# First step of the up projection: order of the TensorE stream for the two half-sequence passes

A Trainium2 kernel in Tile, reviewed for correctness before it was run.

## The reference

~~~python
import math
import jax, jax.numpy as jnp
from jax import lax
import numpy as np
D_MODEL = 1024
BATCH = 1
SEQ = 512
DEPTH = 1
GRID_W = 64
CTX_LEN = 256
EPS = 1e-6
N_MOD = 6
SSD_EXPAND = 2
D_SSD = SSD_EXPAND * D_MODEL
SSD_HEADDIM = 64
SSD_HEADS = D_SSD // SSD_HEADDIM
SSD_GROUPS = 4
SSD_HPG = SSD_HEADS // SSD_GROUPS
SSD_STATE = 128
SSD_CONV = 3
SSD_CHUNK = 128
D_BC = SSD_GROUPS * SSD_STATE
D_XBC = D_SSD + 2 * D_BC
DT_MIN = 1e-3
DT_MAX = 1e-1
ATT_HEADS = 16
ATT_KV_HEADS = 4
ATT_GROUP = ATT_HEADS // ATT_KV_HEADS
ATT_HEADDIM = 64
WINDOW = 128
ATT_BLOCK = 128
D_Q = ATT_HEADS * ATT_HEADDIM
D_KV = ATT_KV_HEADS * ATT_HEADDIM
ROPE_BASE = 10000.0
D_FF = 2816
FFN_CONV = 3
N_BRANCH = 2
Z0 = 0
XBC0 = Z0 + D_SSD
DT0 = XBC0 + D_XBC
Q0 = DT0 + 2 * SSD_HEADS
K0 = Q0 + D_Q
V0 = K0 + D_KV
G0 = V0 + D_KV
D_IN = G0 + N_BRANCH * D_MODEL
kernel_name = 'hybrid_ssd_swa_convffn_dit_block'
def rmsnorm(x, g):
    x32 = x.astype(jnp.float32)
    y = x32 * lax.rsqrt(jnp.mean(x32 * x32, axis=-1, keepdims=True) + EPS)
    return (y * g.astype(jnp.float32)).astype(x.dtype)
def modulate(x, g, shift, scale):
    return rmsnorm(x, g) * (1 + scale) + shift
def dwconv_centred(x, w, b):
    K, C = w.shape
    y = lax.conv_general_dilated(x, w[:, None, :].astype(x.dtype), window_strides=(1,),
                                 padding=[(K // 2, K // 2)],
                                 dimension_numbers=('NWC', 'WIO', 'NWC'),
                                 feature_group_count=C)
    return y + b.astype(x.dtype)
def segsum(a):
    T = a.shape[-1]
    cs = jnp.cumsum(a, axis=-1)
    diff = cs[..., :, None] - cs[..., None, :]
    return jnp.where(jnp.tril(jnp.ones((T, T), dtype=bool)), diff, -jnp.inf)
def ssd_scan(xs, la, bm, cm, h0, with_output):
    f32 = jnp.float32
    Bsz, L, G, R, P = xs.shape
    N = bm.shape[-1]
    T = SSD_CHUNK
    nc = L // T
    xc = xs.astype(f32).reshape(Bsz, nc, T, G, R, P)
    bc = bm.astype(f32).reshape(Bsz, nc, T, G, N)
    cc = cm.astype(f32).reshape(Bsz, nc, T, G, N)
    ac = la.astype(f32).reshape(Bsz, nc, T, G, R).transpose(0, 3, 4, 1, 2)
    cs = jnp.cumsum(ac, axis=-1)
    decay_to_end = jnp.exp(cs[..., -1:] - cs)
    states = jnp.einsum('bcsgn,bgrcs,bcsgrp->bcgrpn', bc, decay_to_end, xc)
    if h0 is None:
        h0 = jnp.zeros((Bsz, G, R, P, N), f32)
    states = jnp.concatenate([h0[:, None].astype(f32), states], axis=1)
    chunk_decay = jnp.exp(segsum(jnp.pad(cs[..., -1], ((0, 0), (0, 0), (0, 0), (1, 0)))))
    states = jnp.einsum('bgrzc,bcgrpn->bzgrpn', chunk_decay, states)
    final = states[:, -1]
    if not with_output:
        return None, final
    cb = jnp.einsum('bclgn,bcsgn->bgcls', cc, bc)
    scores = cb[:, :, None] * jnp.exp(segsum(ac))
    y_diag = jnp.einsum('bgrcls,bcsgrp->bclgrp', scores, xc)
    y_off = jnp.einsum('bclgn,bcgrpn,bgrcl->bclgrp', cc, states[:, :-1], jnp.exp(cs))
    return (y_diag + y_off).reshape(Bsz, L, G, R, P).astype(xs.dtype), final
def ssd_prepare(xbc_raw, dt_raw, conv_w, conv_b, dt_bias, a_log):
    xbc = jax.nn.silu(dwconv_centred(xbc_raw, conv_w, conv_b))
    Bsz, L, _ = xbc.shape
    xs = xbc[..., :D_SSD].reshape(Bsz, L, SSD_GROUPS, SSD_HPG, SSD_HEADDIM)
    bm = xbc[..., D_SSD:D_SSD + D_BC].reshape(Bsz, L, SSD_GROUPS, SSD_STATE)
    cm = xbc[..., D_SSD + D_BC:].reshape(Bsz, L, SSD_GROUPS, SSD_STATE)
    dt = jax.nn.softplus(dt_raw.astype(jnp.float32).reshape(Bsz, L, 2, SSD_HEADS)
                         + dt_bias.astype(jnp.float32))
    la = dt * (-jnp.exp(a_log.astype(jnp.float32)))
    dt = dt.reshape(Bsz, L, 2, SSD_GROUPS, SSD_HPG)
    la = la.reshape(Bsz, L, 2, SSD_GROUPS, SSD_HPG)
    return xs, bm, cm, dt, la
def ssd_bidir(xs, bm, cm, dt, la, h0f, h0b, with_output):
    xf = xs * dt[:, :, 0, :, :, None].astype(xs.dtype)
    xb = xs * dt[:, :, 1, :, :, None].astype(xs.dtype)
    yf, hf = ssd_scan(xf, la[:, :, 0], bm, cm, h0f, with_output)
    yb, hb = ssd_scan(jnp.flip(xb, axis=1), jnp.flip(la[:, :, 1], axis=1), jnp.flip(bm, axis=1),
                      jnp.flip(cm, axis=1), h0b, with_output)
    y = yf + jnp.flip(yb, axis=1) if with_output else None
    return y, hf, hb
def ssd_output(y, xs, z, d_skip, g):
    Bsz, L = y.shape[:2]
    y = y + d_skip.reshape(SSD_GROUPS, SSD_HPG, 1).astype(y.dtype) * xs
    return rmsnorm(y.reshape(Bsz, L, D_SSD) * jax.nn.silu(z), g)
def axial_rope(t, row, col):
    half = ATT_HEADDIM // 2
    inv = ROPE_BASE ** (-jnp.arange(0, half, 2, dtype=jnp.float32) / half)
    def rot(u, pos):
        ang = pos.astype(jnp.float32)[:, None] * inv[None]
        cos = jnp.cos(ang)[None, :, None, :].astype(u.dtype)
        sin = jnp.sin(ang)[None, :, None, :].astype(u.dtype)
        u1, u2 = u[..., :half // 2], u[..., half // 2:]
        return jnp.concatenate([u1 * cos - u2 * sin, u2 * cos + u1 * sin], axis=-1)
    return jnp.concatenate([rot(t[..., :half], row), rot(t[..., half:], col)], axis=-1)
def window_ctx_attention(q, k, v, kc, vc, sink):
    Bsz, L, H, Dh = q.shape
    nb = L // ATT_BLOCK
    scale = Dh ** -0.5
    qb = q.reshape(Bsz, nb, ATT_BLOCK, ATT_KV_HEADS, ATT_GROUP, Dh)
    def band(t):
        tb = t.reshape(Bsz, nb, ATT_BLOCK, ATT_KV_HEADS, Dh)
        tp = jnp.pad(tb, ((0, 0), (1, 1), (0, 0), (0, 0), (0, 0)))
        return jnp.concatenate([tp[:, :-2], tp[:, 1:-1], tp[:, 2:]], axis=2)
    kb, vb = band(k), band(v)
    s_win = jnp.einsum('bnqkgd,bnjkd->bnkgqj', qb, kb) * scale
    s_ctx = jnp.einsum('bnqkgd,bckd->bnkgqc', qb, kc) * scale
    qpos = jnp.arange(nb)[:, None] * ATT_BLOCK + jnp.arange(ATT_BLOCK)[None]
    kpos = (jnp.arange(nb)[:, None] - 1) * ATT_BLOCK + jnp.arange(3 * ATT_BLOCK)[None]
    valid = ((jnp.abs(qpos[:, :, None] - kpos[:, None, :]) <= WINDOW)
             & (kpos >= 0)[:, None, :] & (kpos < L)[:, None, :])
    s_win = jnp.where(valid[None, :, None, None], s_win, -jnp.inf)
    s_sink = jnp.broadcast_to(sink.reshape(1, 1, ATT_KV_HEADS, ATT_GROUP, 1, 1).astype(s_win.dtype),
                              s_win.shape[:-1] + (1,))
    logits = jnp.concatenate([s_win, s_ctx, s_sink], axis=-1).astype(jnp.float32)
    p = jax.nn.softmax(logits, axis=-1).astype(v.dtype)
    nw = 3 * ATT_BLOCK
    Lc = kc.shape[1]
    o = (jnp.einsum('bnkgqj,bnjkd->bnqkgd', p[..., :nw], vb)
         + jnp.einsum('bnkgqc,bckd->bnqkgd', p[..., nw:nw + Lc], vc))
    return o.reshape(Bsz, L, H * Dh)
def ctx_self_attention(q, k, v, sink):
    Bsz, Lc, H, Dh = q.shape
    qg = q.reshape(Bsz, Lc, ATT_KV_HEADS, ATT_GROUP, Dh)
    s = jnp.einsum('bqkgd,bckd->bkgqc', qg, k) * (Dh ** -0.5)
    s_sink = jnp.broadcast_to(sink.reshape(1, ATT_KV_HEADS, ATT_GROUP, 1, 1).astype(s.dtype),
                              s.shape[:-1] + (1,))
    p = jax.nn.softmax(jnp.concatenate([s, s_sink], axis=-1).astype(jnp.float32), axis=-1)
    o = jnp.einsum('bkgqc,bckd->bqkgd', p[..., :Lc].astype(v.dtype), v)
    return o.reshape(Bsz, Lc, H * Dh)
def merge_branches(p, y_ssd, y_att, w_o_ssd, w_o_att, w_out):
    gates = jax.nn.sigmoid(p[..., G0:D_IN])
    g_ssd, g_att = gates[..., :D_MODEL], gates[..., D_MODEL:]
    return (g_ssd * (y_ssd @ w_o_ssd) + g_att * (y_att @ w_o_att)) @ w_out
def token_mixer(h_lat, h_ctx, row, col, w_in, conv_w, conv_b, dt_bias, a_log, d_skip, ssd_g,
                w_o_ssd, w_o_att, sink, w_out, with_ctx_out):
    Bsz, L, _ = h_lat.shape
    Lc = h_ctx.shape[1]
    p_lat = h_lat @ w_in
    p_ctx = h_ctx @ w_in
    xs_c, bm_c, cm_c, dt_c, la_c = ssd_prepare(p_ctx[..., XBC0:DT0], p_ctx[..., DT0:Q0],
                                               conv_w, conv_b, dt_bias, a_log)
    y_c, hf_c, hb_c = ssd_bidir(xs_c, bm_c, cm_c, dt_c, la_c, None, None, with_ctx_out)
    xs_l, bm_l, cm_l, dt_l, la_l = ssd_prepare(p_lat[..., XBC0:DT0], p_lat[..., DT0:Q0],
                                               conv_w, conv_b, dt_bias, a_log)
    y_l, _, _ = ssd_bidir(xs_l, bm_l, cm_l, dt_l, la_l, hf_c, hb_c, True)
    ssd_lat = ssd_output(y_l, xs_l, p_lat[..., Z0:XBC0], d_skip, ssd_g)
    q_l = axial_rope(p_lat[..., Q0:K0].reshape(Bsz, L, ATT_HEADS, ATT_HEADDIM), row, col)
    k_l = axial_rope(p_lat[..., K0:V0].reshape(Bsz, L, ATT_KV_HEADS, ATT_HEADDIM), row, col)
    v_l = p_lat[..., V0:G0].reshape(Bsz, L, ATT_KV_HEADS, ATT_HEADDIM)
    k_c = p_ctx[..., K0:V0].reshape(Bsz, Lc, ATT_KV_HEADS, ATT_HEADDIM)
    v_c = p_ctx[..., V0:G0].reshape(Bsz, Lc, ATT_KV_HEADS, ATT_HEADDIM)
    att_lat = window_ctx_attention(q_l, k_l, v_l, k_c, v_c, sink)
    out_lat = merge_branches(p_lat, ssd_lat, att_lat, w_o_ssd, w_o_att, w_out)
    if not with_ctx_out:
        return out_lat, None
    ssd_ctx = ssd_output(y_c, xs_c, p_ctx[..., Z0:XBC0], d_skip, ssd_g)
    q_c = p_ctx[..., Q0:K0].reshape(Bsz, Lc, ATT_HEADS, ATT_HEADDIM)
    att_ctx = ctx_self_attention(q_c, k_c, v_c, sink)
    out_ctx = merge_branches(p_ctx, ssd_ctx, att_ctx, w_o_ssd, w_o_att, w_out)
    return out_lat, out_ctx
def conv_ffn(h, w_up, conv_w, conv_b, w_down):
    u = dwconv_centred(h @ w_up, conv_w, conv_b)
    a, b = u[..., :D_FF], u[..., D_FF:]
    return (jax.nn.silu(a) * b) @ w_down
def setup_inputs(seed: int = 0) -> dict:
    key = jax.random.key(seed)
    ks = jax.random.split(key, 24)
    f32 = jnp.float32
    def nrm(k, shape, scale):
        return jax.random.normal(k, shape, f32) * scale
    dt0 = jnp.exp(jax.random.uniform(ks[10], (DEPTH, 2, SSD_HEADS), f32,
                                     math.log(DT_MIN), math.log(DT_MAX)))
    return {
        'x': nrm(ks[0], (BATCH, SEQ, D_MODEL), 1.0),
        'c': nrm(ks[1], (BATCH, D_MODEL), 1.0),
        'ctx': nrm(ks[2], (BATCH, CTX_LEN, D_MODEL), 1.0),
        'c_ctx': nrm(ks[3], (D_MODEL,), 1.0),
        'w_mod': nrm(ks[4], (DEPTH, D_MODEL, N_MOD * D_MODEL), 0.5 * D_MODEL ** -0.5),
        'b_mod': nrm(ks[5], (DEPTH, N_MOD * D_MODEL), 0.01),
        'norm1_g': 1.0 + nrm(ks[6], (DEPTH, D_MODEL), 0.05),
        'norm2_g': 1.0 + nrm(ks[7], (DEPTH, D_MODEL), 0.05),
        'w_in': nrm(ks[8], (DEPTH, D_MODEL, D_IN), D_MODEL ** -0.5),
        'ssd_conv_w': nrm(ks[9], (DEPTH, SSD_CONV, D_XBC), SSD_CONV ** -0.5),
        'ssd_conv_b': nrm(ks[11], (DEPTH, D_XBC), 0.01),
        'ssd_dt_bias': dt0 + jnp.log(-jnp.expm1(-dt0)),
        'ssd_a_log': jnp.log(jax.random.uniform(ks[12], (DEPTH, 2, SSD_HEADS), f32, 1.0, 16.0)),
        'ssd_d': 1.0 + nrm(ks[13], (DEPTH, SSD_HEADS), 0.1),
        'ssd_norm_g': 1.0 + nrm(ks[14], (DEPTH, D_SSD), 0.05),
        'w_o_ssd': nrm(ks[15], (DEPTH, D_SSD, D_MODEL), D_SSD ** -0.5),
        'w_o_att': nrm(ks[16], (DEPTH, D_Q, D_MODEL), D_Q ** -0.5),
        'att_sink': nrm(ks[17], (DEPTH, ATT_HEADS), 0.5),
        'w_out': nrm(ks[18], (DEPTH, D_MODEL, D_MODEL), D_MODEL ** -0.5),
        'w_up': nrm(ks[19], (DEPTH, D_MODEL, 2 * D_FF), D_MODEL ** -0.5),
        'ffn_conv_w': nrm(ks[20], (DEPTH, FFN_CONV, 2 * D_FF), FFN_CONV ** -0.5),
        'ffn_conv_b': nrm(ks[21], (DEPTH, 2 * D_FF), 0.01),
        'w_down': nrm(ks[22], (DEPTH, D_FF, D_MODEL), D_FF ** -0.5),
        'final_g': 1.0 + nrm(ks[23], (D_MODEL,), 0.05),
    }
def reference(x, c, ctx, c_ctx, w_mod, b_mod, norm1_g, norm2_g, w_in, ssd_conv_w, ssd_conv_b,
              ssd_dt_bias, ssd_a_log, ssd_d, ssd_norm_g, w_o_ssd, w_o_att, att_sink, w_out,
              w_up, ffn_conv_w, ffn_conv_b, w_down, final_g):
    L = x.shape[1]
    ROWS = L // GRID_W
    row = jnp.broadcast_to(jnp.arange(ROWS)[:, None], (ROWS, GRID_W)).reshape(-1)
    col = jnp.broadcast_to(jnp.arange(GRID_W)[None, :], (ROWS, GRID_W)).reshape(-1)
    for l in range(DEPTH):
        last = l == DEPTH - 1
        mod = jax.nn.silu(c) @ w_mod[l] + b_mod[l]
        sh1, sc1, gt1, sh2, sc2, gt2 = jnp.split(mod[:, None, :], N_MOD, axis=-1)
        mod_c = jax.nn.silu(c_ctx) @ w_mod[l] + b_mod[l]
        csh1, csc1, cgt1, csh2, csc2, cgt2 = jnp.split(mod_c, N_MOD, axis=-1)
        h_lat = modulate(x, norm1_g[l], sh1, sc1)
        h_ctx = modulate(ctx, norm1_g[l], csh1, csc1)
        o_lat, o_ctx = token_mixer(h_lat, h_ctx, row, col, w_in[l], ssd_conv_w[l], ssd_conv_b[l],
                                   ssd_dt_bias[l], ssd_a_log[l], ssd_d[l], ssd_norm_g[l],
                                   w_o_ssd[l], w_o_att[l], att_sink[l], w_out[l], not last)
        x = x + gt1 * o_lat
        x = x + gt2 * conv_ffn(modulate(x, norm2_g[l], sh2, sc2), w_up[l], ffn_conv_w[l],
                               ffn_conv_b[l], w_down[l])
        if not last:
            ctx = ctx + cgt1 * o_ctx
            ctx = ctx + cgt2 * conv_ffn(modulate(ctx, norm2_g[l], csh2, csc2), w_up[l],
                                        ffn_conv_w[l], ffn_conv_b[l], w_down[l])
    return rmsnorm(x, final_g)
_drawn_inputs = setup_inputs
def setup_inputs(seed=0):
    import zlib
    import numpy as np
    out = dict(_drawn_inputs(seed))
    spreads = {}
    factors = {'ctx': 3.87,
     'b_mod': 5.243,
     'norm1_g': 4.355,
     'norm2_g': 3.575,
     'ssd_conv_b': 23.441,
     'ssd_d': 55.552,
     'ssd_norm_g': 6.632,
     'att_sink': 8.0,
     'ffn_conv_b': 8.0}
    for name, (base, spread) in spreads.items():
        noise = np.random.default_rng([zlib.crc32(name.encode()), seed]).standard_normal(out[name].shape)
        drawn = base * np.exp(spread * noise) if base else spread * noise
        out[name] = __import__('jax').numpy.asarray(drawn.astype(out[name].dtype))
    for name, factor in factors.items():
        out[name] = (out[name] * factor).astype(out[name].dtype)
    return out
~~~

## The kernel before

This version passed the check below.

Parts that the change does not touch are left out, as marked.

~~~python
from contextlib import ExitStack
import numpy as np
import concourse.bass as bass
import concourse.tile as tile
from concourse import bacc, bass_utils, mybir
from concourse._compat import with_exitstack
F32 = mybir.dt.float32
F32R = mybir.dt.float32r
U8 = mybir.dt.uint8
AF = mybir.ActivationFunctionType
ALU = mybir.AluOpType
AX = mybir.AxisListType
PSUM = bass.MemoryType.PSUM
DRAM = bass.MemoryType.DRAM
P = 128
D = 1024
L = 512
LC = 256
KT = D // P
EPS = 1e-6
NFF = 22
NEG = -1e30
V_BMOD = 0
V_N1 = 48
V_N2 = 56
V_FG = 64
V_SG = 72
V_CW = 88
V_CB = 160
V_FW = 184
V_FB = 316
NV = 360
# ... lines 33 to 64 left out
):
    nc = tc.nc
    V, S, G, T = nc.vector, nc.scalar, nc.gpsimd, nc.tensor
    cpool = ctx.enter_context(tc.tile_pool(name="cpool", bufs=1))
    wpool = ctx.enter_context(tc.tile_pool(name="wpool", bufs=2))
    hpool = ctx.enter_context(tc.tile_pool(name="hpool", bufs=1))
    tpool = ctx.enter_context(tc.tile_pool(name="tpool", bufs=2))
    dpool = ctx.enter_context(tc.tile_pool(name="dpool", bufs=1, space=DRAM))
    banks_ = {}
    def psum_pools(**sizes):
# ... lines 75 to 77 left out
        for name, (n, w) in sizes.items():
            pool = s.enter_context(tc.tile_pool(name="p" + name, bufs=n, space=PSUM, reuse_waits="tile"))
            banks_[name] = pool, w
    def bank(name):
        pool, w = banks_[name]
        return pool.tile([P, 512 * w], F32, tag=name, name=name)
# ... lines 84 to 92 left out
    TMP = {"ta": 3, "tb": 2, "tc": 2, "te": 2, "tm": 1}
    def tmp(tag):
        return tpool.tile([P, 512], F32, tag=tag, name=tag, bufs=TMP[tag])
# ... lines 96 to 114 left out
    def load_raw(key):
        a, n = src[key]
        r = wpool.tile([P, 1024], F32, tag="raw", name="wraw", bufs=3)
# ... lines 118 to 122 left out
    def load(key):
# ... lines 124 to 126 left out
        hi = wpool.tile([P, 1024], F32R, tag="whi", name="whi", bufs=2)
        lo = wpool.tile([P, 1024], F32R, tag="wlo", name="wlo", bufs=2)
# ... lines 129 to 145 left out
    BETWEEN = []
    def gemm(targets, w, nk=KT, m=P, k0=0, first=True, last=True, ks=None):
        hi, lo = w
        for k in range(nk) if ks is None else ks:
# ... lines 150 to 158 left out
    ident = cpool.tile([P, P], F32, name="ident")
    vec = cpool.tile([P, NV], F32, name="vec")
    ccs = cpool.tile([P, KT, 2], F32, name="ccs")
    bcs = cpool.tile([P, 48], F32, name="bcs")
    nsink = cpool.tile([P, 16], F32, name="nsink")
    dtv = cpool.tile([64, 2], F32, name="dtv")
    sel = cpool.tile([P, P], U8, name="sel")
    ones = cpool.tile([P, P], F32, name="ones")
    rmsc = cpool.tile([P, 2], F32, name="rmsc")
    phalf = cpool.tile([P, 4], F32, name="phalf")
    csil = cpool.tile([P, KT, 2], F32, name="csil")
    half = cpool.tile([P, NV - V_CW], F32, name="half")
    a1 = cpool.tile([P, KT, 2], F32, name="a1")
    s1 = cpool.tile([P, KT, 2], F32, name="s1")
    bp1 = cpool.tile([P, KT], F32, name="bp1")
    mod2 = cpool.tile([P, 32], F32, name="mod2")
    ta_d = dpool.tile([8, P, L], F32, name="ta_d")
    ts_d = dpool.tile([8, P, L], F32, name="ts_d")
    zs_d = dpool.tile([16, P, L], F32, name="zs_d")
    ao_d = dpool.tile([8, P, L], F32, name="ao_d")
    yz_d = dpool.tile([16, P, L], F32, name="yz_d")
    cs_d = dpool.tile([64, L], F32, name="cs_d")
    tt_d = dpool.tile([64, 4], F32, name="tt_d")
# ... lines 182 to 185 left out
    def rms_sums(ps, part, nblk, c, first, last):
        for i in range(nblk):
            T.matmul(
                ps[:, i : i + 1], part[:, i * P : (i + 1) * P], rmsc[:, c : c + 1],
                start=first and i == 0, stop=last, skip_group_check=True,
            )
    def rms_root(ps, nblk, eps):
        rs = cpool.tile([P, 4], F32, tag="rs", name="rs", bufs=2)
        ms = cpool.tile([P, 4], F32, tag="ms", name="ms", bufs=2)
# ... lines 195 to 213 left out
    def in_sbuf(pb, nblk, name):
        full = hpool.tile([P, nblk * P], F32, tag="rbc%d" % nblk, name=name)
        S.copy(full, pb[:, : nblk * P])
        return full
    hlh = hpool.tile([P, KT, L], F32R, tag="hlh", name="hlh")
    hll = hpool.tile([P, KT, L], F32R, tag="hll", name="hll")
    hch = hpool.tile([P, KT, LC], F32R, tag="hch", name="hch")
    hcl = hpool.tile([P, KT, LC], F32R, tag="hcl", name="hcl")
    LAT = lambda ps: (ps[:, :L], hlh, hll)
    CTX = lambda ps: (ps[:, :LC], hch, hcl)
    ssq = hpool.tile([P, L], F32, name="ssq")
    apool = ExitStack()
    ap = apool.enter_context(tc.tile_pool(name="apool", bufs=1))
    cosb = ap.tile([P, L], F32, name="cosb")
    sinb = ap.tile([P, L], F32, name="sinb")
    winm = ap.tile([P, 896], F32, name="winm")
    banks_first = {}
    with tc.tile_pool(name="spool", bufs=1) as sp:
        xs_ = sp.tile([P, KT, L], F32, name="xsb")
        xc_ = sp.tile([P, KT, LC], F32, name="xcb")
        csil32 = sp.tile([P, KT, 32], F32, name="csil32")
        sel2 = sp.tile([P, 2], F32, name="sel2")
        def load_mod(i):
            t = sp.tile([P, 4, 256], F32, tag="wm", name="wm", bufs=5)
            nc.sync.dma_start(t, wm1[i].rearrange("p (k c) -> p k c", k=4))
            return t
        def load_w0(j):
            r = sp.tile([P, 640], F32, tag="w0", name="w0", bufs=3)
# ... lines 242 to 265 left out
        def mod(j):
# ... lines 267 to 274 left out
            for i in range(2):
                T.matmul(pmod[:, 256 + 2 * i : 258 + 2 * i], row[:, i * P : (i + 1) * P], sel2, start=True, stop=True)
            V.tensor_scalar(s1[:, j, :], pmod[:, 256:258], col(V_BMOD, j), None, ALU.add)
            V.tensor_scalar(a1[:, j, :], pmod[:, 258:260], bp1[:, j : j + 1], col(V_N1, j), ALU.add, ALU.mult)
# ... lines 279 to 293 left out
        def norm(j):
            hi = sp.tile([P, 640], F32R, tag="w0h", name="w0h", bufs=2)
            lo = sp.tile([P, 640], F32R, tag="w0l", name="w0l", bufs=2)
# ... lines 297 to 305 left out
        def products(j):
# ... lines 307 to 313 left out
            def vals(t, hh, hl, c0):
                wh, wl = hi[:, 384:640], lo[:, 384:640]
                a, b = hh[:, j, c0 : c0 + P], hl[:, j, c0 : c0 + P]
                po = pv[t // 2][:, (t % 2) * 256 : (t % 2) * 256 + 256]
                T.matmul(po, a, wh, start=st and t % 2 == 0, stop=False, skip_group_check=True)
                T.matmul(po, a, wl, start=False, stop=False, skip_group_check=True)
                T.matmul(po, b, wh, start=False, stop=en, skip_group_check=True)
            for c in range(3):
                stat(c, pk[c] if c < 2 else pq0, hlh, hll, st, en)
            for t in range(4):
                vals(t, hlh, hll, t * P)
            for c in range(2):
                stat(c, pkc[:, c * LC : (c + 1) * LC], hch, hcl, st and c == 0, en, skip_group_check=True)
            for t in range(4, 6):
                vals(t, hch, hcl, (t - 4) * P)
# ... lines 329 to 367 left out
    def m_step(i):
        cg, kk = i // 4, i % 4
        def fn(r):
# ... lines 371 to 380 left out
            if kk == 3:
                ps = misb()
                for c in range(4):
                    T.matmul(ps[:, c : c + 1], acc[:, c * P : (c + 1) * P], ones[:, 0:1], start=True, stop=True)
                z = slice(4 * cg, 4 * cg + 4)
                V.tensor_tensor(mod2[:, z], ps[:, 0:4], vec[:, V_BMOD + 16 + 4 * cg : V_BMOD + 20 + 4 * cg], ALU.add)
        return [("m", i)], fn
    a2pool = ExitStack()
    a2p = a2pool.enter_context(tc.tile_pool(name="a2pool", bufs=1, reuse_waits="tile"))
    att_pool = ExitStack()
    att = att_pool.enter_context(tc.tile_pool(name="attpool", bufs=1, side="right")).tile([P, 8, L], F32, name="att")
    khi = a2p.tile([P, 4, 768], F32R, name="khi")
    klo = a2p.tile([P, 4, 768], F32R, name="klo")
    vst = a2p.tile([P, 6, 4, P], F32R, name="vst")
# ... lines 395 to 415 left out
    Q = {}
    def q_split(ps, t):
        r = rope(ps, 1.0)
        for u in range(2):
            a, b = 64 * u, 64 - 64 * u
            q = a2p.tile([P, L], F32R, tag="q", name="q", bufs=7)
# ... lines 422 to 443 left out
    def block(j, b):
# ... lines 445 to 450 left out
        mneg = a2p.tile([P, 4], F32, tag="mneg", name="mneg", bufs=2)
        den = a2p.tile([P, 4], F32, tag="den", name="den", bufs=2)
        pts = []
        for i in range(4):
# ... lines 455 to 457 left out
            for z in (con, lat) if b == 3 else (lat, con):
                w = len(z) * P
                for v, k in enumerate((khi, klo)):
                    T.matmul(
                        ps[:, o : o + w], Q[h][:, b * P : (b + 1) * P], k[:, j, z[0] * P : z[0] * P + w],
                        start=v == 0 and o % 512 in (0, P), stop=v == 1, skip_group_check=True,
                    )
                o += w
            p = a2p.tile([P, 640], F32, tag="p", name="p", bufs=7)
# ... lines 467 to 473 left out
        es = a2p.tile([P, 4], F32, tag="es", name="es", bufs=2)
# ... lines 475 to 481 left out
        for c, t in enumerate(order):
# ... lines 483 to 485 left out
            pth = a2p.tile([P, L], F32R, tag="pth", name="pth", bufs=2)
            ptl = a2p.tile([P, L], F32R, tag="ptl", name="ptl", bufs=2)
# ... lines 488 to 499 left out
    F = {}
# ... lines 501 to 513 left out
    tabp = bpool.enter_context(tc.tile_pool(name="tabp", bufs=1, reuse_waits="tile"))
    TA = tabp.tile([P, 4, P], F32, name="TA")
    TB = tabp.tile([P, 4, P], F32, name="TB")
    TC = tabp.tile([P, 4, 64], F32, name="TC")
    eT = tabp.tile([P, 64, 4], F32, name="eT")
    epool = ExitStack()
    ep = epool.enter_context(tc.tile_pool(name="epool", bufs=1, reuse_waits="tile"))
    atth = ep.tile([P, 8, L], F32R, name="atth")
    attl = ep.tile([P, 8, L], F32R, name="attl")
    def dt_tables(w):
# ... lines 524 to 526 left out
        v = ep.tile(shp, F32, tag="d0", name="dv")
        e = ep.tile(shp, F32, tag="d1", name="de")
        u = ep.tile(shp, F32, tag="d2", name="du")
        u2 = ep.tile(shp, F32, tag="d3", name="du2")
        S.activation(v[:, :L], pl[:64, :L], AF.Identity, bias=dtv[:, 0:1])
        S.activation(v[:, L:], pc[:64, :LC], AF.Identity, bias=dtv[:, 0:1])
        nA = cpool.tile([64, 1], F32, name="nA")
# ... lines 534 to 548 left out
        ln = ep.tile([64, L], F32, tag="d4", name="dln")
        V.tensor_scalar(ln, dt[:, :L], 2.0 ** -60, None, ALU.max)
        S.activation(ln, ln, AF.Ln)
        deep = ep.tile([64, L], U8, tag="d5", name="ddeep")
# ... lines 553 to 563 left out
        tt = cpool.tile([64, 6], F32, name="tt")
# ... lines 565 to 568 left out
        tb = cpool.tile([P, 256], F32, name="tb")
        nc.sync.dma_start(tb, tt_d.rearrange("a b -> (a b)").partition_broadcast(P))
        S.activation(eT.rearrange("p a b -> p (a b)"), tb, AF.Exp)
        sa = ep.tile([P, 768], F32, tag="d6", name="dsa")
        sb = ep.tile([P, L], F32, tag="d7", name="dsb")
# ... lines 574 to 615 left out
    bp = bpool.enter_context(tc.tile_pool(name="bpool", bufs=1, reuse_waits="tile"))
# ... lines 617 to 632 left out
    GR = [{} for _ in range(4)]
    TURN = []
# ... lines 635 to 641 left out
    def proj_steps(g):
        d = GR[g]
        def b_fn(w):
            d["xs"] = bp.tile([P, 4, 512], F32, tag="xs", name="xs", bufs=2)
            d["xsc"] = bp.tile([P, 2, 512], F32, tag="xsc", name="xsc", bufs=1)
            d["Bkc"] = bp.tile([P, 2, P], F32, tag="Bkc", name="Bkc", bufs=2)
            d["Bk"] = bp.tile([P, 4, P], F32, tag="Bk", name="Bk", bufs=2)
            d["BT"] = bp.tile([P, L], F32, tag="BT", name="BT", bufs=2)
# ... lines 650 to 658 left out
        def c_fn(w):
            d["CT"] = bp.tile([P, L], F32, tag="CT", name="CT", bufs=2)
# ... lines 661 to 686 left out
    def ssd_steps(g):
        d = GR[g]
        def weigh(x, c, w):
            xw = bp.tile([P, 512], F32, tag="xw", name="xw", bufs=2)
            V.tensor_tensor(h8(xw), h8(x[:, c, :]), bc64(w), ALU.mult)
            return xw
        def new_state(dr):
            return bp.tile([P, 512], F32, tag="st%d" % dr, name="st", bufs=4 if dr else 2)
# ... lines 695 to 697 left out
        def advance(s, dr, c, xw):
            z0 = 32 * dr + 8 * g
            ps = misb()
            T.matmul(ps, d["Bk"][:, c, :], xw, start=True, stop=True)
            n = new_state(dr)
            G.tensor_tensor(h8(n), h8(s), bc64(eT[:, z0 : z0 + 8, c]), ALU.mult)
            V.tensor_tensor(n, n, ps, ALU.add)
            return n
        def states():
# ... lines 707 to 734 left out
            d["y"] = bp.tile([P, 4, 512], F32, tag="y", name="y", bufs=1)
        def chunk_in(c):
            fb = []
            for dr in range(2):
                f = bp.tile([P, 8, P], F32, tag="fb", name="fb", bufs=4)
# ... lines 740 to 745 left out
            tok = slice(c * P, (c + 1) * P)
            T.matmul(cb[:, :P], d["BT"][:, tok], d["CT"][:, tok], start=True, stop=True)
            cbd = bp.tile([P, 1], F32, tag="cbd", name="cbd", bufs=2)
            junk = bp.tile([P, P], F32, tag="junk", name="junk", bufs=1)
# ... lines 750 to 752 left out
            coef = bp.tile([P, 8], F32, tag="coef", name="coef", bufs=2)
            V.scalar_tensor_tensor(coef, TB[:, c, 96 + 8 * g : 104 + 8 * g], cbd, bcs[:, 8 * g : 8 * g + 8], ALU.mult, ALU.add)
            d["E"], d["coef"] = [], coef
            for q in range(2):
                E = bp.tile([P, 4, P], F32, tag="E", name="E", bufs=3)
# ... lines 758 to 769 left out
        def chunk_out(c):
# ... lines 771 to 773 left out
            for dr, s in ((0, d["Sf"]), (1, d["Sb"][c])):
                ps = misb()
                T.matmul(ps, d["CT"][:, tok], s, start=True, stop=True)
                z0 = 32 * dr + 8 * g
                t = tmp("te")
# ... lines 779 to 781 left out
            for h in range(8):
                T.matmul(
                    yd[:, h * 64 : (h + 1) * 64], d["E"][h // 4][:, h % 4, :], xs[:, c, h * 64 : (h + 1) * 64],
                    start=True, stop=True,
                )
            dx = bp.tile([P, 512], F32, tag="tf", name="dx", bufs=1)
            G.tensor_tensor(h8(dx), h8(xs[:, c, :]), bc64(coef), ALU.mult)
            G.tensor_tensor(dx, dx, parts[1], ALU.add)
            G.tensor_tensor(dx, dx, parts[0], ALU.add)
            V.tensor_tensor(y[:, c, :], yd, dx, ALU.add)
            if c < 3:
                d["Sf"] = advance(d["Sf"], 0, c, weigh_in(0, c))
        def gate():
            y = d["y"]
            if g == 0:
                dump("y", y[:, 1, :])
            for ct in range(4):
                i = 4 * g + ct
                zt = bp.tile([P, L], F32, tag="zs", name="zs", bufs=2)
                nc.sync.dma_start(zt, zs_d[i])
                ps = misb()
                for c in range(4):
                    T.transpose(ps[:, c * P : (c + 1) * P], y[:, c, ct * P : (ct + 1) * P], ident)
                yz = bp.tile([P, 512], F32, tag="tg", name="yz", bufs=2)
                V.tensor_tensor(yz, ps, zt, ALU.mult)
                nc.sync.dma_start(yz_d[i], yz)
                if i == 0:
                    S.activation(ssq, yz, AF.Square)
                else:
                    sq = bp.tile([P, 512], F32, tag="th", name="sq", bufs=1)
                    S.activation(sq, yz, AF.Square)
                    G.tensor_tensor(ssq, ssq, sq, ALU.add)
        r = [([], states)]
        for c in range(4):
            r += [([], lambda c=c: chunk_in(c)), ([], lambda c=c: chunk_out(c))]
        return r + [([], gate)]
    msteps = [m_step(i) for i in range(32)]
    prog = proj_steps(0)
    for g in range(4):
        s = ssd_steps(g)
        f = fill[n2 + g : n2 + 1 + g]
        b = proj_steps(g + 1) if g < 3 else fill[n2 + 4 : n3]
        m = msteps[2 * g : 2 * g + 2]
        prog += s[0:1] + f + b[0:1] + s[1:2] + m[0:1] + b[1:2]
        for c in range(4):
            prog += s[2 + 2 * c : 4 + 2 * c] if c < 3 else s[8:9]
            prog += b[2 + c : 3 + c]
            if c == 1:
                prog += m[1:2]
        prog += s[9:10]
    run(prog)
    bpool.close()
    c1pool = ExitStack()
    cp = c1pool.enter_context(tc.tile_pool(name="c1pool", bufs=1, reuse_waits="tile"))
    ldt = [cp.tile([P, L], F32, name="ld%d" % i) for i in range(3)]
    yh, yl = [None] * 4, [None] * 4
    for i, n in ((0, "h"), (3, "h"), (0, "l"), (1, "h"), (1, "l"), (2, "h"), (2, "l"), (3, "l")):
        (yh if n == "h" else yl)[i] = cp.tile([P, 4, L], F32R, name="y%s%d" % (n, i))
    def y_split():
        for k in range(16):
            t = tmp("ta") if k < 4 else ldt[k % 3] if k % 6 < 3 else cp.tile([P, L], F32, tag="ld", name="ld", bufs=3)
            nc.sync.dma_start(t, yz_d[k])
            h, l = yh[k // 4][:, k % 4, :], yl[k // 4][:, k % 4, :]
            S.activation(h, t, AF.Copy, scale=col(V_SG, k))
            V.scalar_tensor_tensor(l, t, col(V_SG, k), raw(h), ALU.mult, ALU.subtract)
    mh = hpool.tile([P, 8, L], F32R, tag="hlh", name="mh")
    ml = hpool.tile([P, 8, L], F32R, tag="hll", name="ml")
    def os_step(o):
        def fn(w0, w1):
            ld = []
            for i, s in enumerate((ts_d, ta_d, ao_d)):
                t = ldt[i] if o % 2 else cp.tile([P, L], F32, tag="ld", name="ld", bufs=3)
                nc.sync.dma_start(t, s[o])
                ld.append(t)
            ts, ta, ao = ld
            if o > 1:
                gates(ts, ta, ao)
            ps = accb()
            for u in range(4):
                gemm([(ps, yh[u], yl[u])], (w0, w1)[u // 2], k0=-4 * (u % 2), first=u == 0, last=u == 3, ks=range(4 * (u % 2), 4 * (u % 2) + 4))
            if o == 0:
                rs = rms_sums_of([ssq], 4, 1, 4.0 * EPS)
                F["os"] = lambda: merge(ps, ts, ta, ao, o)
                F["rm"] = rs
                return
            if o == 1:
                F["rs"] = in_sbuf(rms_spread(F["rm"], 4, late=True), 4, "r_s")
                F["os"]()
            merge(ps, ts, ta, ao, o)
        def gates(ts, ta, ao):
            V.scalar_tensor_tensor(ao, ta, 1.0, ao, ALU.add, ALU.mult)
            V.scalar_tensor_tensor(ts, ts, 1.0, F["rs"], ALU.add, ALU.mult)
        def merge(ps, ts, ta, ao, o):
            if o < 2:
                gates(ts, ta, ao)
            u = tmp("tb")
            V.tensor_tensor(u, ps, ts, ALU.mult)
            V.tensor_tensor(u, u, ao, ALU.add)
            S.copy(mh[:, o, :], u)
            V.tensor_tensor(ml[:, o, :], u, raw(mh[:, o, :]), ALU.subtract)
            if o == 0:
                dump("merged", u)
        return [("os", 2 * o), ("os", 2 * o + 1)], fn
    x1 = [hpool.tile([P, 4, L], F32, tag=t, name="x1") for t in ("hch", "hcl")]
    q2 = hpool.tile([P, L], F32, name="q2")
    g1h = cpool.tile([P, 8], F32, name="g1h")
    a2 = cpool.tile([P, 8], F32, name="a2")
    def vectors():
        V.scalar_tensor_tensor(a2, mod2[:, 16:24], 1.0, vec[:, V_N2 : V_N2 + 8], ALU.add, ALU.mult)
    HL = L // 2
    HALF = [slice(0, HL), slice(HL, L)]
    def add_square(q, x, o):
        if o == 0:
            S.activation(q, x, AF.Square)
        else:
            sq = tmp("tc")
            S.activation(sq, x, AF.Square)
            V.tensor_tensor(q, q, sq, ALU.add)
    def half_gemm(ps, xh, xl, z, ws, split, after={}):
        n, nk = 0, sum(split)
        for (wh, wl), m in zip(ws, split):
            for k in range(m):
                c = slice(k * P, (k + 1) * P)
                h, l = xh[:, n, z], xl[:, n, z]
                T.matmul(ps[:, :HL], wh[:, c], h, start=n == 0, stop=False)
                T.matmul(ps[:, :HL], wh[:, c], l, start=False, stop=False)
                T.matmul(ps[:, :HL], wl[:, c], h, start=False, stop=n == nk - 1)
                if n in after:
                    after[n]()
                n += 1
    def half_sums(pf, q, u):
        rms_sums(pf[:, 2 * u : 2 * u + 2], q[:, HALF[u]], 2, 0, u == 0, False)
    def half_squares(parts):
        r = []
        for x in parts:
            r.append(tmp("tc")[:, :HL])
            S.activation(r[-1], x, AF.Square)
        return r
    def half_root(pf, sqs, u):
        for n, sq in enumerate(sqs):
            rms_sums(pf[:, 2 * u : 2 * u + 2], sq, 2, 0, False, n == len(sqs) - 1)
        return rms_root(pf[:, 2 * u : 2 * u + 2], 2, EPS)
    def out_step(o):
        def fn(w):
            xt = tmp("te")
            nc.sync.dma_start(xt, xT[o // 2, :, (o % 2) * L : (o % 2 + 1) * L])
            ps = accb()
            gemm([(ps, mh, ml)], w)
            if o == 0:
                V.tensor_scalar_mul(g1h, mod2[:, 0:8], 0.5)
            xo = x1[o // 4][:, o % 4, :]
            V.scalar_tensor_tensor(xo, ps, g1h[:, o : o + 1], xt, ALU.mult, ALU.add)
            add_square(q2, xo, o)
        return [("out", o)], fn
    def out_last(w6, w7):
        xt = [tmp("te") for _ in range(2)]
        for i in range(2):
            nc.sync.dma_start(xt[i], xT[3, :, i * L : (i + 1) * L])
        pf = F["pf"] = misb()
        F["r2"] = []
        def root():
            F["rs2"] = half_root(pf, F["sq2"], 0)
        def spread():
            F["r2"].append(rms_spread(F["rs2"], 2))
        if True:
            for u, z in enumerate(HALF):
                for i, w in enumerate((w6, w7)):
                    ps = accb()
                    half_gemm(ps, mh, ml, z, [w], [8], {} if u == 0 else {1: spread} if i else {4: root})
                    if i == 0:
                        half_sums(pf, q2, u)
                    V.scalar_tensor_tensor(
                        x1[1][:, 2 + i, z], ps[:, :HL], g1h[:, 6 + i : 7 + i], xt[i][:, z], ALU.mult, ALU.add
                    )
                F["sq2"] = half_squares([x1[1][:, 2 + i, z] for i in range(2)])
    h2h = hpool.tile([P, KT, L], F32R, tag="hlh", name="h2h")
    h2l = hpool.tile([P, KT, L], F32R, tag="hll", name="h2l")
    def norm2_k(k, u):
        a, s, z = a2[:, k : k + 1], mod2[:, 8 + k : 9 + k], HALF[u]
        xr = tmp("tb")[:, :HL]
        V.scalar_tensor_tensor(xr, x1[k // 4][:, k % 4, z], a, F["r2"][u][:, :HL], ALU.mult, ALU.mult)
        S.activation(h2h[:, k, z], xr, AF.Identity, bias=s)
        V.scalar_tensor_tensor(h2l[:, k, z], xr, s, raw(h2h[:, k, z]), ALU.add, ALU.subtract)
    def close_c1():
        c1pool.close()
        c2pool = ctx.enter_context(tc.tile_pool(name="c2pool", bufs=1, reuse_waits="tile"))
        F["h"] = c2pool.tile([P, NFF, L], F32R, name="fh")
        F["l"] = c2pool.tile([P, NFF, L], F32R, name="fl")
    def up_first(pa, pb, t):
        a = tmp("ta")
        conv_half(pa, L, V_FW, V_FB, t, 44, a)
        th = tmp("tb")
        S.activation(th, a, AF.Tanh)
        V.scalar_tensor_tensor(a, th, 1.0, a, ALU.add, ALU.mult)
        return a
    def up_second(a, pb, t):
        b = tmp("tc")
        i = NFF + t
        S.activation(b, pb, AF.Identity, scale=col(V_FW, 44 + i), bias=col(V_FB, i))
        V.scalar_tensor_tensor(b[:, 1:], pb[:, :-1], col(V_FW, i), b[:, 1:], ALU.mult, ALU.add)
        V.scalar_tensor_tensor(b[:, :-1], pb[:, 1:], col(V_FW, 88 + i), b[:, :-1], ALU.mult, ALU.add)
        V.tensor_tensor(a, a, b, ALU.mult)
        S.copy(F["h"][:, t, :], a)
        V.tensor_tensor(F["l"][:, t, :], a, raw(F["h"][:, t, :]), ALU.subtract)
    def up_step(t):
        def fn(wa, wb):
            pa, pb = accb(), accb()
            if t == 0:
                with tc.manual_schedule(engines={mybir.EngineType.PE}):
                    for u, z in enumerate(HALF):
                        for k in range(KT):
                            norm2_k(k, u)
                            if u == 0 and k == 3:
                                F["rs2"] = half_root(F["pf"], F["sq2"], 1)
                            if u == 0 and k == 5:
                                F["r2"].append(rms_spread(F["rs2"], 2))
                            for ps, (wh, wl) in ((pa, wa), (pb, wb)):
                                c, st, en = slice(k * P, (k + 1) * P), u == 0 and k == 0, k == KT - 1
                                kw = dict(skip_group_check=True)
                                T.matmul(ps[:, z], wh[:, c], h2h[:, k, z], start=st, stop=False, **kw)
                                T.matmul(ps[:, z], wh[:, c], h2l[:, k, z], start=False, stop=False, **kw)
                                T.matmul(ps[:, z], wl[:, c], h2h[:, k, z], start=False, stop=en, **kw)
                a = up_first(pa, pb, t)
            else:
                gemm([(pa, h2h, h2l)], wa)
                a = up_first(pa, pb, t)
                gemm([(pb, h2h, h2l)], wb)
            up_second(a, pb, t)
        return [("up", t), ("up", NFF + t)], fn
    q3 = hpool.tile([P, L], F32, tag="q2", name="q3")
    def down_step(o):
        def fn(*w):
            ps = accb()
            for i, n in ((0, 8), (1, 8), (2, 6)):
                gemm([(ps, F["h"], F["l"])], w[i], nk=n, k0=8 * i, first=i == 0, last=i == 2)
            xo = x1[o // 4][:, o % 4, :]
            V.scalar_tensor_tensor(xo, ps, mod2[:, 24 + o : 25 + o], xo, ALU.mult, ALU.add)
            add_square(q3, xo, o)
        return [("dn", 3 * o + i) for i in range(3)], fn
    def down_last(*w):
        pf = misb()
        for u in range(2):
            half_sums(pf, q3, u)
        scaled, r = {}, {}
        def finish(u, r3):
            z = HALF[u]
            if u:
                r3s = tmp("tc")[:, :HL]
                S.copy(r3s, r3[:, :HL])
            for cs in ((0, 1), (2, 3), (4,), (5, 6), (7,)):
                t = tmp("ta").rearrange("p (a b) -> p a b", a=2)
                for v, c in enumerate(cs):
                    if u and c in scaled:
                        G.tensor_tensor(t[:, v, :], scaled[c], r3s, ALU.mult)
                    else:
                        V.scalar_tensor_tensor(
                            t[:, v, :], x1[c // 4][:, c % 4, z], col(V_FG, c), r3[:, :HL], ALU.mult, ALU.mult
                        )
                n = len(cs)
                nc.sync.dma_start(out[cs[0] * P : (cs[0] + n) * P, z].rearrange("(a p) t -> p a t", a=n), t[:, :n, :])
        def root():
            r["s"] = half_root(pf, r["sq"], 0)
        def spread():
            finish(0, rms_spread(r["s"], 2))
        for i, c in enumerate((5, 6)):
            scaled[c] = tmp("te")[:, :HL]
            S.activation(scaled[c], x1[1][:, c % 4, HALF[1]], AF.Copy, scale=col(V_FG, c))
        if True:
            for u, z in enumerate(HALF):
                ps = accb()
                half_gemm(ps, F["h"], F["l"], z, w, [8, 8, 6], {5: root, 11: spread} if u else {})
                xo = x1[1][:, 3, z]
                V.scalar_tensor_tensor(xo, ps[:, :HL], mod2[:, 31:32], xo, ALU.mult, ALU.add)
                r["sq"] = half_squares([xo])
            r["s"] = half_root(pf, r["sq"], 1)
            finish(1, rms_spread(r["s"], 2))
    run(
        [([], y_split)]
        + fill[n3:]
        + [os_step(o) for o in range(2)]
        + weave([os_step(o) for o in range(2, 8)], msteps[8:18])
        + weave([out_step(o) for o in range(6)], msteps[18:24])
        + [([], vectors)]
        + [([("out", 6), ("out", 7)], out_last), ([], close_c1)]
        + weave([up_step(t) for t in range(NFF)], msteps[24:])
        + [down_step(o) for o in range(7)]
        + [([("dn", 21 + i) for i in range(3)], down_last)]
    )
def _cols(w, cols):
    n = len(cols) // P
    k = w.shape[0] // P
    return np.ascontiguousarray(w[:, cols].reshape(k, P, n, P).transpose(2, 1, 0, 3).reshape(n, P, k * P))
def _per_channel(v):
    return v.reshape(-1, P).T
def pack(
    x, c, ctx, c_ctx, w_mod, b_mod, norm1_g, norm2_g, w_in, ssd_conv_w, ssd_conv_b, ssd_dt_bias, ssd_a_log, ssd_d,
    ssd_norm_g, w_o_ssd, w_o_att, att_sink, w_out, w_up, ffn_conv_w, ffn_conv_b, w_down, final_g,
):
    f = lambda a: np.asarray(a)
    x, c, ctx, c_ctx, w_mod, w_in = f(x), f(c), f(ctx), f(c_ctx), f(w_mod)[0], f(w_in)[0]
    w_o_ssd, w_o_att, w_out, w_up, w_down = f(w_o_ssd)[0], f(w_o_att)[0], f(w_out)[0], f(w_up)[0], f(w_down)[0]
    ca = np.ascontiguousarray
    z0, xbc0, dt0 = 0, 2048, 5120
    q0 = dt0 + 64
    k0, v0, g0 = q0 + 1024, q0 + 1280, q0 + 1536
    half = np.r_[0:16, 32:48, 16:32, 48:64]
    perm = lambda base, heads: np.concatenate([base + 64 * h + half for h in range(heads)])
    A = np.arange
    d = {}
    d["xT"] = ca(x[0].T.reshape(4, 2, P, L).transpose(0, 2, 1, 3).reshape(4, P, 2 * L))
    d["ctxT"] = ca(ctx[0].T.reshape(2, 4, P, LC).transpose(0, 2, 1, 3).reshape(2, P, 4 * LC))
    d["cc"] = ca(np.stack([c[0], c_ctx], 1).reshape(KT, P, 2).transpose(1, 0, 2))
    cw, fw = f(ssd_conv_w)[0], f(ffn_conv_w)[0]
    d["vecs"] = ca(
        np.concatenate(
            [_per_channel(f(a)) for a in (b_mod[0], norm1_g[0], norm2_g[0], final_g, ssd_norm_g[0])]
            + [_per_channel(cw[i]) for i in range(3)]
            + [_per_channel(f(ssd_conv_b)[0])]
            + [_per_channel(fw[i]) for i in range(3)]
            + [_per_channel(f(ffn_conv_b)[0])],
            axis=1,
        )
    )
    d["dta"] = ca(np.stack([f(ssd_dt_bias)[0].reshape(64), f(ssd_a_log)[0].reshape(64)], 1))
    d["bc"] = ca(np.concatenate([f(ssd_d)[0], f(att_sink)[0]]))
    d["wm1"] = ca(w_mod[:, :2048].reshape(2, 4, P, 2, KT, P).transpose(4, 0, 2, 1, 3, 5).reshape(16, P, 1024))
    d["wm2"] = ca(w_mod[:, 2048:].reshape(4, 2, P, 8, 512).transpose(3, 0, 2, 1, 4).reshape(8, 4, P, 1024))
    d["wq"] = _cols(w_in, perm(q0, 16))
    d["w0"] = ca(w_in[:, np.r_[perm(k0, 4), perm(q0, 2), v0:g0]].reshape(KT, P, 640))
    d["wdt"] = ca(w_in[:, dt0:q0].reshape(KT, P, 64).transpose(1, 0, 2).reshape(P, 512))
    d["wx"] = _cols(w_in, A(xbc0, dt0))
    d["wz"] = _cols(w_in, A(z0, xbc0))
    d["wg"] = _cols(w_in, A(g0, g0 + 2048))
    d["woa"] = _cols(w_o_att, A(1024))
    d["wos"] = _cols(w_o_ssd, A(1024))
    d["wout"] = _cols(w_out, A(1024))
    d["wup"] = _cols(w_up, A(2 * NFF * P))
    d["wdn"] = _cols(w_down, A(1024))
    d["ident_d"] = np.eye(P, dtype=np.float32)
    inv = (10000.0 ** (-np.arange(0, 32, 2, dtype=np.float32) / np.float32(32))).astype(np.float32)
    t = np.arange(L)
    ang = np.concatenate([(t // 64).astype(np.float32)[None] * inv[:, None], (t % 64).astype(np.float32)[None] * inv[:, None]])
    cos, sin = np.cos(ang).astype(np.float32), np.sin(ang).astype(np.float32)
    d["cos_d"] = ca(np.tile(cos, (4, 1)))
    d["sin_d"] = ca(np.tile(np.concatenate([-sin, sin]), (2, 1)))
    qq, kk = np.arange(P)[:, None], np.arange(384)[None]
    win = np.where((kk >= qq) & (kk <= qq + 256), 0.0, -NEG).astype(np.float32)
    zero = np.zeros((P, 256), np.float32)
    d["win_d"] = np.concatenate([zero, win, zero], axis=1)
    d["sel_d"] = (np.arange(P)[:, None] > np.arange(P)[None]).astype(np.float32)
    return d
def kernel(**inputs):
    arrays = pack(**inputs)
    nc = bacc.Bacc("TRN2", target_bir_lowering=False, num_devices=1)
    aps = {k: nc.dram_tensor(k, a.shape, mybir.dt.from_np(a.dtype), kind="ExternalInput").ap() for k, a in arrays.items()}
    out = nc.dram_tensor("out", (D, L), F32, kind="ExternalOutput").ap()
    with tile.TileContext(nc) as tc:
        tile_hybrid_layer(tc, out=out, **aps)
    nc.finalize()
    res = bass_utils.run_bass_kernel_spmd(nc, [arrays], core_ids=[0])
    return np.ascontiguousarray(res.results[0]["out"].T)[None]
~~~

## The change

The first up-projection step overlaps the second RMS normalisation with its matmuls. It works on one half of the sequence at a time, feeding both output banks as each normalised block appears, and produces the second half's row scale partway through. The change drops the explicit TensorE ordering around this section and lets the scheduler place those instructions by dependency and priority, as in the rest of the kernel. The arithmetic, tiles and weights are unchanged.

~~~diff
--- before.py
+++ after.py
@@ -986,9 +986,9 @@
     def up_step(t):
         def fn(wa, wb):
             pa, pb = accb(), accb()
             if t == 0:
-                with tc.manual_schedule(engines={mybir.EngineType.PE}):
+                if True:
                     for u, z in enumerate(HALF):
                         for k in range(KT):
                             norm2_k(k, u)
                             if u == 0 and k == 3:
~~~

## The check

The check is the build for the chip, then a run in the instruction-level simulator with its race detector on. The run must end, and the outputs must be finite and agree with the reference within bounds. The ways it can end:

A. it passes
B. a data race: two accesses to the same memory (SBUF, PSUM or DRAM) that nothing orders, a PSUM bank conflict among them
C. a semaphore race: a wait that different increments can meet, or an increment or clear that is not ordered with a wait and can change what the wait sees
D. deadlock or hang: instructions wait on each other for ever, whether the build finds the cycle, the simulator stops, or the run times out
E. NaN or inf turns up in an output or on the way
F. wrong values: finite, but they differ from the reference by more than the check allows
G. a read of memory that was never written or still holds another tile's data, or an access out of bounds
H. the build refuses the kernel: no space, an operand or instruction that the hardware rules do not allow, or a check of the builder such as low-precision accumulation
I. the chip stops the program with an error

## The review, before the run

The diff replaces `with tc.manual_schedule(engines={mybir.EngineType.PE}):` by `if True:`. Operands, flags, tiles and emission order all stay the same. What can change is the order in which TensorE receives the matmuls of `up_step(0)`, the two `rms_sums` calls in `half_root`, the `rms_spread`, and nearby ready work. The question is whether any result depended on the forced order rather than on a tracked dependency.

**Accumulation flags in `pa` and `pb`: the place deserving least trust.**
- Each is used as one 512-column fp32 bank, split by `HALF` into columns 0–255 and 256–511.
- Only `st = u == 0 and k == 0` starts a group, so each bank gets one start. The u = 1 half relies on that start having cleared the whole bank's written-bits. The Trainium skill's PSUM page gives this behaviour: the clear covers the full 2 KiB bank, and a later non-start write overwrites where the bit is clear.
- If a u = 1 matmul ran before the start, the start would clear its bits and a later matmul would overwrite its partial sum.
- Tile orders same-bank accesses within a tensor, which keeps the halves in emission order even though their columns are disjoint.
- Data flow agrees. A u = 1 matmul needs `h2h[:, k, z]`, which needs `F["r2"][1]`. That comes from the second `rms_spread`, emitted at k = 5 of the first half.
- The start matmul needs only `wh` and block 0 of half 0, the earliest inputs available for that bank.
- Each half-column range gets 8 × 3 = 24 matmuls per bank. Any reordering among non-start ones would change only rounding.

**The sums bank `F["pf"]`.**
- `half_sums` starts only at `u == 0` and `i == 0`; the other columns use cleared bits.
- The u = 1 `half_root` adds into `pf[:, 2:4]` and then reads it. Those accesses share one tile and stay ordered.
- The u = 0 root and spread already run in `out_last` without forced order, under `if True:`. `down_last` uses the same start-once pattern.

**PSUM reads against writes.**
- `up_first(pa, pb, t)` reads `pa` after all its matmuls through tracked dependencies. `up_second` does the same for `pb`.
- `norm2_k` reads `F["r2"][u]` from the tile that `rms_spread` wrote. Semaphores come from the final schedule, so a new order gets its own waits.

**Slots and deadlock.**
- Both weight pairs are live through the step: `whi` and `wlo` have `bufs=2`, and `wa` plus `wb` use exactly two. The next pair waits for their last matmul, as before.
- `tb` has two slots. `norm2_k` writes one, and VectorE and ScalarE consume it without TensorE.
- `tc` has two slots, held by the u = 1 squares in `F["sq2"]` until `half_root`. `up_second` takes `tc` only later.
- `pf` and the spread results come before the later `m_step` uses of `misb()`. First writes within a tag keep code order, so a ready `m_step` cannot take the slot the second spread needs.
- `up_step(1)` needs both halves of `h2h` and `h2l`, so its accumulators cannot start early and block this step.
- The pool sizes and the body of `rms_spread` are not shown, which leaves a small residual risk.

**Tile reuse.** `h2h` and `h2l` take over the `hlh` and `hll` slots from `mh` and `ml`. Release depends on the last `out_last` matmul, and that dependency was never supplied by the removed context.

**Shapes, dtypes, numerics.** These are unchanged. Every column of `pa` and `pb` is written before it is read. No new memory is allocated.

The removed context looks like a performance hint. Default scheduling still carries the data, bank and slot dependencies.

A 0.89, B 0.01, C 0.01, D 0.04, E 0.005, F 0.025, G 0.005, H 0.01, I 0.005

Forecast: A

## The result

The version passed the check.

## An earlier try

An earlier version of this change deadlocked:

~~~text
DeadlockException: Deadlock detected!
Tile whi_11163 (needed by I-11165, InstTensorCopy from kernel.py::121) is waiting for a slot of tag 'whi' (without tag= or offset=, a tile's tag is its name) of pool 'wpool' (bufs=2); all of that tag's slots are held by whi_11080, whi_11157.
If the tiles on a line above must be live at the same time, raise bufs= for their tag or give some of them another tag.
  line 1138, in kernel: with tile.TileContext(nc) as tc:
~~~

From that version to this one:

~~~diff
--- before.py
+++ after.py
@@ -1040,19 +1040,19 @@
                 n = len(cs)
                 nc.sync.dma_start(out[cs[0] * P : (cs[0] + n) * P, z].rearrange("(a p) t -> p a t", a=n), t[:, :n, :])
         def root():
             r["s"] = half_root(pf, r["sq"], 0)
         def spread():
             finish(0, rms_spread(r["s"], 2))
         for i, c in enumerate((5, 6)):
             scaled[c] = tmp("te")[:, :HL]
             S.activation(scaled[c], x1[1][:, c % 4, HALF[1]], AF.Copy, scale=col(V_FG, c))
-        with tc.manual_schedule(engines={mybir.EngineType.PE}):
+        if True:
             for u, z in enumerate(HALF):
                 ps = accb()
                 half_gemm(ps, F["h"], F["l"], z, w, [8, 8, 6], {5: root, 11: spread} if u else {})
                 xo = x1[1][:, 3, z]
                 V.scalar_tensor_tensor(xo, ps[:, :HL], mod2[:, 31:32], xo, ALU.mult, ALU.add)
                 r["sq"] = half_squares([xo])
             r["s"] = half_root(pf, r["sq"], 1)
             finish(1, rms_spread(r["s"], 2))
     run(
~~~

## Why

The change removes an ordering constraint and nothing else. The result holds if every needed order in the first up-projection step comes from data, bank or slot dependencies.

**The bank start.** `pa` and `pb` each hold both halves in one bank, and only `u == 0 and k == 0` gives a start. That matmul is the first one emitted into its tile. Tile keeps same-bank accesses within a tensor in order, so the start stays ahead of the other 47 matmuls into that tile (2 halves × 8 blocks × 3, less one). Data flow favours the same order without enforcing it: half 1 reads `h2h[:, k, z]`, which `norm2_k` scales with `F["r2"][1]`, emitted at k = 5 of half 0, but that scale is not computed from the start matmul. A start at every `k == 0` combined with swapped loops, k outside and u inside, would have broken this. Half 1's start would clear half 0's bits after block 0, and block 1 would overwrite it. Not run.

**The sums bank.** `half_root(F["pf"], F["sq2"], 1)` adds without a start into the columns that `half_sums` opened in `out_last`. Adds and read share one tile, so they stay ordered.

**Scratch slots.** The two half 1 squares in `F["sq2"]` fill the two `tc` slots, and `up_second` takes the tag later in code order. The sums matmuls that release them need the squares, `rmsc` and the earlier accesses of `F["pf"]`, none of which waits for `up_second`, so no cycle forms through this tag.

**Weight slots.** `whi` and `wlo` have two slots each and this step uses `wa` and `wb`. Both pairs can stay live through both halves, whether TensorE is ordered by hand or freely. That fits the version before, which also built.

The earlier try shows what forced order does when the count does not fit. It already had the plain `if True:` in `up_step`. The printed difference is one line in `down_last`, where it had `tc.manual_schedule(engines={mybir.EngineType.PE})`.

`down_last` takes three weight pairs, and `half_gemm` walks all of them, split `[8, 8, 6]`, once per half:

- Half 0 reads the third pair from block 16, while half 1 still needs the first pair through block 7 and the second through block 15.
- Slots are taken in code order, so the two holders in the message fit the first two pairs and the waiter fits the third.
- With TensorE fixed, half 0's block 16 stands before all of half 1. It needs the third pair, which needs a `whi` slot. The first pair releases its slot only after half 1's block 7, which is queued behind half 0's block 16.

The message names that shape: one `whi` waits, two others hold both slots. It does not name the loop; the one-line difference points to it.

The two halves have separate `accb()` tiles. With free order, half 1's first eight blocks can therefore move ahead of half 0's block 16 and free a slot. The matmuls of `root`, which need half 0's result, are not inputs to those blocks and can wait. The version before and the one under review both passed in this form, so the free schedule does find such an order. The actual instruction order is not printed.

The evidence does not settle several things. No run shown has both blocks forced; by the same argument it would deadlock in `down_last`. Most of `load`, the bodies of `run` and `rms_spread` and the PSUM pool sizes are left out, so their share in the order cannot be traced. No timing is shown, so what the removed ordering was worth in speed is open.

## On a chip

The pass shows nothing of speed: whether the free order leaves TensorE idle around the norm is open, and the Trainium skill's "TensorE: Matmul & The Clock Gate" page says idle gaps of a few microseconds drop its clock. For the shared half banks, the skill's PSUM page reports the whole-bank clear as measured on trn2, but nothing shown ran this kernel on a chip.

## The review in hindsight

The forecast was right. The deciding steps were that same-bank accesses of one tile stay in emission order, which keeps the start first, and that `wa` plus `wb` exactly fill the two `whi` slots. The remark that data flow agrees adds no order of its own: half 1 does need `F["r2"][1]`, but that value is not computed from the start matmul, and its place in the code binds nothing once the order is free.

One phrase was too narrow. The review called the removed context something that "looks like a performance hint". For this block that was not refuted, since the kernel passed with and without it. The earlier try shows that such a context can decide whether the kernel builds: it fixes TensorE order and so fixes how long weight slots are held. The review cited `down_last` for its start pattern but did not count its weights there. `[("dn", 21 + i) for i in range(3)]` against `bufs=2`, with every pair read in both halves, shows that this sibling block cannot keep its emitted TensorE order. That count would have shown that a forced order bears on slots and not just on speed; by itself it does not show that freeing `up_step` is safe.

## What to carry to other kernels

When an explicit engine order is added or removed, count the operands that stay live across the ordered block against the slots of their tag. Two passes over three weight pairs in two slots deadlocked at build time under a fixed TensorE order, and passed when the second pass could move forward. When the order is removed, check that each accumulation bank's single start still comes first through a tracked dependency, such as same-bank order within one tile. A later matmul's input being emitted after the start is not by itself such a dependency.
